# Input-row squares for the first norm shared between ScalarE and GpSimd through idle attention buffers, with later bias-skew traffic and reordered weight splits

A Trainium2 kernel in raw Bass, reviewed for correctness before it was run.

## The reference

~~~python
import functools
import jax, jax.numpy as jnp
from jax import lax
import numpy as np
D_MODEL = 2048
BATCH = 1
SEQ = 512
DEPTH = 1
DEC_BATCH = 1
DEC_SEQ = 32
PAST_LEN = 128
CHUNK = 64
LEFT_CHUNKS = 8
WINDOW = LEFT_CHUNKS * CHUNK
BAND = (LEFT_CHUNKS + 1) * CHUNK
HEAD_DIM = 128
D_A = D_MODEL // 2
N_HEADS_A = D_A // HEAD_DIM
D_M = D_MODEL // 4
N_HEADS_M = D_M // HEAD_DIM
N_MEM = 256
D_RNN = D_MODEL // 4
N_RNN_BLOCKS = 8
RNN_BLOCK = D_RNN // N_RNN_BLOCKS
CONV_B = 4
LRU_C = 8.0
D_FF = 3 * D_MODEL
CONV_F = 3
REL_CLIP = 256
EPS = 1e-6
D_MIX = D_A + D_M + D_RNN
D_IN = 3 * D_A + D_M + 2 * D_RNN
SPLITS = (D_A, 2 * D_A, 3 * D_A, 3 * D_A + D_M, 3 * D_A + D_M + D_RNN)
NEG = -1e30
kernel_name = 'hybrid_stream_chunk_encoder'
def rmsnorm(x, g):
    xf = x.astype(jnp.float32)
    y = xf * lax.rsqrt(jnp.mean(xf * xf, axis=-1, keepdims=True) + EPS)
    return (y * g.astype(jnp.float32)).astype(x.dtype)
def causal_dwconv(x, past, w, b):
    width = w.shape[0]
    t = x.shape[1]
    xp = jnp.concatenate([past, x], axis=1)
    y = b
    for k in range(width):
        y = y + w[k] * xp[:, k:k + t]
    return y, xp[:, -(width - 1):]
def softmax_attend(q, k, v, bias):
    s = jnp.einsum('...qhd,...khd->...hqk', q, k).astype(jnp.float32) * (HEAD_DIM ** -0.5) + bias
    p = jax.nn.softmax(s, axis=-1)
    return jnp.einsum('...hqk,...khd->...qhd', p.astype(v.dtype), v)
def rel_bias(table, dist):
    idx = jnp.clip(dist, -REL_CLIP, REL_CLIP) + REL_CLIP
    return jnp.take(table, idx, axis=1).astype(jnp.float32)
def band_attention_prompt(q, k, v, rel_table):
    b, s, h, dh = q.shape
    nc = s // CHUNK
    pad = ((0, 0), (WINDOW, 0), (0, 0), (0, 0))
    kp = jnp.pad(k, pad)
    vp = jnp.pad(v, pad)
    idx = jnp.arange(nc)[:, None] * CHUNK + jnp.arange(BAND)[None, :]
    kb = kp[:, idx]
    vb = vp[:, idx]
    qb = q.reshape(b, nc, CHUNK, h, dh)
    dist = jnp.arange(CHUNK)[:, None] + WINDOW - jnp.arange(BAND)[None, :]
    valid = jnp.where(idx >= WINDOW, 0.0, NEG).astype(jnp.float32)
    bias = rel_bias(rel_table, dist)[None] + valid[:, None, None, :]
    out = softmax_attend(qb, kb, vb, bias[None])
    return out.reshape(b, s, h, dh)
def band_attention_sample(q, k, v, k_past, v_past, rel_table):
    p_len = k_past.shape[1]
    t = q.shape[1]
    kk = jnp.concatenate([k_past, k], axis=1)
    vv = jnp.concatenate([v_past, v], axis=1)
    dist = (p_len + jnp.arange(t))[:, None] - jnp.arange(p_len + t)[None, :]
    return softmax_attend(q, kk, vv, rel_bias(rel_table, dist)[None])
def memory_kv(mem, g_mem, w_mem_kv, g_k_m):
    b, n, _ = mem.shape
    k, v = jnp.split(rmsnorm(mem, g_mem) @ w_mem_kv, 2, axis=-1)
    k = rmsnorm(k.reshape(b, n, N_HEADS_M, HEAD_DIM), g_k_m)
    return k, v.reshape(b, n, N_HEADS_M, HEAD_DIM)
def _lin_combine(left, right):
    a1, b1 = left
    a2, b2 = right
    return a1 * a2, a2 * b1 + b2
def rg_lru(x, h0, w_a, b_a, w_i, b_i, lam):
    b, t, _ = x.shape
    xb = x.reshape(b, t, N_RNN_BLOCKS, RNN_BLOCK)
    def gate(w, bias):
        z = jnp.einsum('btni,nij->btnj', xb, w).reshape(b, t, D_RNN) + bias
        return jax.nn.sigmoid(z.astype(jnp.float32))
    r = gate(w_a, b_a)
    i = gate(w_i, b_i)
    log_a = -LRU_C * r * jax.nn.softplus(-lam.astype(jnp.float32))
    a = jnp.exp(log_a)
    u = jnp.sqrt(-jnp.expm1(2.0 * log_a)) * (i * x.astype(jnp.float32))
    a_cum, b_cum = lax.associative_scan(_lin_combine, (a, u), axis=1)
    h = a_cum * h0.astype(jnp.float32)[:, None] + b_cum
    return h.astype(x.dtype), h[:, -1].astype(x.dtype)
def trunk_layer(x, attn_a, mem_k, mem_v, b_conv_past, b_h0, f_conv_past,
                g_attn, w_in, g_q_a, g_k_a, g_q_m, conv_b_w, conv_b_b,
                w_rg_a, b_rg_a, w_rg_i, b_rg_i, lru_lambda, w_out,
                g_ffn, w_up, conv_f_w, conv_f_b, w_down):
    b, t, _ = x.shape
    z = rmsnorm(x, g_attn) @ w_in
    q_a, k_a, v_a, q_m, x_b, g_b = jnp.split(z, SPLITS, axis=-1)
    q_a = rmsnorm(q_a.reshape(b, t, N_HEADS_A, HEAD_DIM), g_q_a)
    k_a = rmsnorm(k_a.reshape(b, t, N_HEADS_A, HEAD_DIM), g_k_a)
    v_a = v_a.reshape(b, t, N_HEADS_A, HEAD_DIM)
    o_a = attn_a(q_a, k_a, v_a).reshape(b, t, D_A)
    q_m = rmsnorm(q_m.reshape(b, t, N_HEADS_M, HEAD_DIM), g_q_m)
    o_m = softmax_attend(q_m, mem_k, mem_v, 0.0).reshape(b, t, D_M)
    xc, b_conv_new = causal_dwconv(x_b, b_conv_past, conv_b_w, conv_b_b)
    h, b_h_new = rg_lru(xc, b_h0, w_rg_a, b_rg_a, w_rg_i, b_rg_i, lru_lambda)
    o_b = h * jax.nn.gelu(g_b)
    x = x + jnp.concatenate([o_a, o_m, o_b], axis=-1) @ w_out
    up = rmsnorm(x, g_ffn) @ w_up
    up, f_conv_new = causal_dwconv(up, f_conv_past, conv_f_w, conv_f_b)
    val, gt = jnp.split(up, 2, axis=-1)
    x = x + (jax.nn.gelu(gt) * val) @ w_down
    return x, k_a, v_a, b_conv_new, b_h_new, f_conv_new
def setup_inputs(seed: int = 0) -> dict:
    key = jax.random.key(seed)
    keys = jax.random.split(key, 40)
    counter = [0]
    f32 = jnp.float32
    def nk():
        k = keys[counter[0]]
        counter[0] += 1
        return k
    def nrm(shape, scale=1.0):
        return jax.random.normal(nk(), shape, f32) * scale
    def gain(shape):
        return 1.0 + 0.1 * nrm(shape)
    L = DEPTH
    a_rows = min(WINDOW, PAST_LEN)
    inputs = {
        'x_prompt': nrm((BATCH, SEQ, D_MODEL)),
        'x_sample': nrm((DEC_BATCH, DEC_SEQ, D_MODEL)),
        'cache_a_k': nrm((L, DEC_BATCH, a_rows, N_HEADS_A, HEAD_DIM)),
        'cache_a_v': nrm((L, DEC_BATCH, a_rows, N_HEADS_A, HEAD_DIM)),
        'cache_mem_k': nrm((L, DEC_BATCH, N_MEM, N_HEADS_M, HEAD_DIM)),
        'cache_mem_v': nrm((L, DEC_BATCH, N_MEM, N_HEADS_M, HEAD_DIM)),
        'cache_b_conv': nrm((L, DEC_BATCH, CONV_B - 1, D_RNN)),
        'state_b_h': nrm((L, DEC_BATCH, D_RNN), 0.5),
        'cache_f_conv': nrm((L, DEC_BATCH, CONV_F - 1, 2 * D_FF)),
        'mem_prompt': nrm((BATCH, N_MEM, D_MODEL)),
        'g_attn': gain((L, D_MODEL)),
        'w_in': nrm((L, D_MODEL, D_IN), D_MODEL ** -0.5),
        'g_q_a': gain((L, HEAD_DIM)),
        'g_k_a': gain((L, HEAD_DIM)),
        'rel_table': nrm((L, N_HEADS_A, 2 * REL_CLIP + 1), 0.3),
        'g_q_m': gain((L, HEAD_DIM)),
        'g_k_m': gain((L, HEAD_DIM)),
        'g_mem': gain((L, D_MODEL)),
        'w_mem_kv': nrm((L, D_MODEL, 2 * D_M), D_MODEL ** -0.5),
        'conv_b_w': nrm((L, CONV_B, D_RNN), CONV_B ** -0.5),
        'conv_b_b': nrm((L, D_RNN), 0.02),
        'w_rg_a': nrm((L, N_RNN_BLOCKS, RNN_BLOCK, RNN_BLOCK), RNN_BLOCK ** -0.5),
        'b_rg_a': nrm((L, D_RNN), 0.02),
        'w_rg_i': nrm((L, N_RNN_BLOCKS, RNN_BLOCK, RNN_BLOCK), RNN_BLOCK ** -0.5),
        'b_rg_i': nrm((L, D_RNN), 0.02),
    }
    a0 = jax.random.uniform(nk(), (L, D_RNN), f32, 0.9, 0.999)
    s = a0 ** (1.0 / LRU_C)
    inputs['lru_lambda'] = jnp.log(s) - jnp.log1p(-s)
    inputs['w_out'] = nrm((L, D_MIX, D_MODEL), D_MIX ** -0.5)
    inputs['g_ffn'] = gain((L, D_MODEL))
    inputs['w_up'] = nrm((L, D_MODEL, 2 * D_FF), D_MODEL ** -0.5)
    inputs['conv_f_w'] = nrm((L, CONV_F, 2 * D_FF), CONV_F ** -0.5)
    inputs['conv_f_b'] = nrm((L, 2 * D_FF), 0.02)
    inputs['w_down'] = nrm((L, D_FF, D_MODEL), D_FF ** -0.5)
    return inputs
def reference(x_prompt, x_sample, cache_a_k, cache_a_v, cache_mem_k, cache_mem_v,
              cache_b_conv, state_b_h, cache_f_conv, mem_prompt,
              g_attn, w_in, g_q_a, g_k_a, rel_table, g_q_m, g_k_m, g_mem, w_mem_kv,
              conv_b_w, conv_b_b, w_rg_a, b_rg_a, w_rg_i, b_rg_i, lru_lambda,
              w_out, g_ffn, w_up, conv_f_w, conv_f_b, w_down):
    xp, xs = x_prompt, x_sample
    bp, sp, _ = xp.shape
    keep = min(WINDOW, sp)
    ak_p, av_p, mk_p, mv_p, bc_p, bh_p, fc_p = [], [], [], [], [], [], []
    ak_s, av_s, bc_s, bh_s, fc_s = [], [], [], [], []
    for l in range(DEPTH):
        shared = (g_attn[l], w_in[l], g_q_a[l], g_k_a[l], g_q_m[l], conv_b_w[l], conv_b_b[l],
                  w_rg_a[l], b_rg_a[l], w_rg_i[l], b_rg_i[l], lru_lambda[l], w_out[l],
                  g_ffn[l], w_up[l], conv_f_w[l], conv_f_b[l], w_down[l])
        mem_k, mem_v = memory_kv(mem_prompt, g_mem[l], w_mem_kv[l], g_k_m[l])
        xp, k_a, v_a, bc, bh, fc = trunk_layer(
            xp, functools.partial(band_attention_prompt, rel_table=rel_table[l]),
            mem_k, mem_v,
            jnp.zeros((bp, CONV_B - 1, D_RNN), xp.dtype),
            jnp.zeros((bp, D_RNN), xp.dtype),
            jnp.zeros((bp, CONV_F - 1, 2 * D_FF), xp.dtype),
            *shared)
        ak_p.append(k_a[:, sp - keep:])
        av_p.append(v_a[:, sp - keep:])
        mk_p.append(mem_k)
        mv_p.append(mem_v)
        bc_p.append(bc)
        bh_p.append(bh)
        fc_p.append(fc)
        xs, k_a, v_a, bc, bh, fc = trunk_layer(
            xs, functools.partial(band_attention_sample, k_past=cache_a_k[l],
                                  v_past=cache_a_v[l], rel_table=rel_table[l]),
            cache_mem_k[l], cache_mem_v[l], cache_b_conv[l], state_b_h[l], cache_f_conv[l],
            *shared)
        ak_s.append(k_a)
        av_s.append(v_a)
        bc_s.append(bc)
        bh_s.append(bh)
        fc_s.append(fc)
    return (xp, xs,
            jnp.stack(ak_p), jnp.stack(av_p), jnp.stack(mk_p), jnp.stack(mv_p),
            jnp.stack(bc_p), jnp.stack(bh_p), jnp.stack(fc_p),
            jnp.stack(ak_s), jnp.stack(av_s), jnp.stack(bc_s), jnp.stack(bh_s), jnp.stack(fc_s))
_drawn_inputs = setup_inputs
def setup_inputs(seed=0):
    import zlib
    import numpy as np
    out = dict(_drawn_inputs(seed))
    spreads = {}
    factors = {'g_q_a': 5.729, 'g_q_m': 8.0, 'b_rg_a': 8.0, 'b_rg_i': 8.0, 'conv_f_b': 3.698}
    for name, (base, spread) in spreads.items():
        noise = np.random.default_rng([zlib.crc32(name.encode()), seed]).standard_normal(out[name].shape)
        drawn = base * np.exp(spread * noise) if base else spread * noise
        out[name] = __import__('jax').numpy.asarray(drawn.astype(out[name].dtype))
    for name, factor in factors.items():
        out[name] = (out[name] * factor).astype(out[name].dtype)
    return out
~~~

## The kernel before

This version passed the check below.

Parts that the change does not touch are left out, as marked.

~~~python
from contextlib import ExitStack
import concourse.bass as bass
from concourse import mybir
ALU = mybir.AluOpType
ACT = mybir.ActivationFunctionType
F32 = mybir.dt.float32
F32R = mybir.dt.float32r
P = 128
D = 2048
KT = D // P
SEQ, DEC = 512, 32
ROWS = SEQ + DEC
HALF = ROWS // 2
BODY = SEQ - HALF
N_MEM = 256
HA, HM = 8, 4
D_A, D_M, D_RNN = HA * P, HM * P, 512
RT = D_RNN // P
PAST = 128
D_FF = 6144
FT = D_FF // P
CB, CF = 4, 3
GROUP = 4
NG = FT // GROUP
EPS = 1e-6
MASKED = -1e30
CHUNK = 64
REL = 256
Q_TILES = SEQ // P
TILES = Q_TILES + 1
EXT = 640
PER_H = 3
U_MEM = 0
U_QX = U_MEM + 2 * HM
U_HEAD = U_QX + 2 * HM
U_GB = U_HEAD + 3 * HA
U_OUT = U_GB + RT
U_FF = U_OUT + KT
UP, DOWN = 2 * GROUP, KT * GROUP // 16
FF_PER = UP + DOWN
U_LOOP = U_FF + UP
DOWN_TILES = 16 // GROUP
FF_TILES = UP + KT
U_LAST = U_LOOP + FF_PER * (NG - 1)
PAR = {}
# ... lines 46 to 53 left out
N_PAR = _n
N_MEMROWS = 0
N_MEMK = 1
N_XROWS = N_MEMK + HM
N_QM = N_XROWS + 1
N_HEAD = N_QM + HM
N_X1ROWS = N_HEAD + 2 * HA
W_MEMV = 0
W_M = W_MEMV + HM
PER_M = TILES + 2
W_A = W_M + PER_M * HM
PER_A = 2 + TILES + 2
# ... lines 66 to 78 left out
def encoder(nc, xT, memT, cache_kT, cache_v, cache_mkT, cache_mv, params, rel_table, w_in,
            w_mem_kv, w_rg_a, w_rg_i, w_out, w_up, w_down,
            yT, kT_out, vT_out, mkT_out, mvT_out, b_conv_out, b_h_out, f_conv_out):
    with ExitStack() as ctx:
        def sb(name, shape, dt=F32):
            return ctx.enter_context(nc.sbuf_tensor(name, shape, dt))
        def sem(name):
            return ctx.enter_context(nc.semaphore(name))
        up_w = ROWS + 2 * (CF - 1)
        UP_W = up_w + DEC
# ... lines 89 to 118 left out
        kT = place(at, "kT", [P, ROWS])
        v_rows = place(at, "v_rows", [P, TILES, P])
        prob = [place(at, f"prob{t}", [P, max(t + 1, 2) * P]) for t in range(Q_TILES)]
        prob.append(place(at, "prob_s", [P, N_MEM]))
        probT = place(at, "probT", [P, 10 * P + 2 * DEC])
        bias = place(at, "bias", [P, 2, SEQ])
        past = place(at, "past", [P, 2, 4, P])
        rg = place(at, "rg", [P, 2, RT, P])
        xb = place(at, "xb", [P, ROWS + 2 * (CB - 1)])
        scale_q = place(at, "scale_q", [P, 2])
        lam = place(at, "lam", [P, 7, RT])
# ... lines 130 to 132 left out
        row_inv = place(at, "row_inv", [P, TILES])
        b_last = place(at, "b_last", [P, RT, 2 * (CB - 1)])
        h_last = place(at, "h_last", [P, RT, 2])
        assert overlay + at[0] <= nc.sbuf_top, (at, nc.sbuf_top - overlay)
# ... lines 137 to 141 left out
        sd1 = place(at_ff, "sd1", [P, 2, HALF])
        sum1 = place(at_ff, "sum1", [P, ROWS])
        sq1 = place(at_ff, "sq1", [P, ROWS])
        assert overlay + at_ff[0] <= nc.sbuf_top, (at_ff, nc.sbuf_top - overlay)
        xc, ga, gi, dec, tan = (rows[:, n, :] for n in range(5))
        q_m = [rows[:, 5, :], rows[:, 6, :]]
        sum0, sq0 = qT[:, :], kT[:, :]
        early = [t[:, c, 0:N_MEM] for t in (z, sq, sd) for c in range(2)]
        early += [vT[:, 0:N_MEM], vT[:, N_MEM:2 * N_MEM]]
        spread, table = probT[0:HA, 0:EXT], probT[0:HA, EXT:EXT + 2 * REL + 1]
        slots = [ctx.enter_context(nc.psum_tensor(f"out{n}", [P, 2, 512], F32)) for n in range(4)]
        scores, flip = slots[2][:, 0, :], slots[2][:, 1, :]
        means = slots[3]
        ext_dram = nc.dram_tensor("bias_by_distance", [HA, EXT], F32, kind="Internal")
        skew_dram = nc.dram_tensor("bias_skewed", [HA, P, SEQ], F32, kind="Internal")
        raw_loaded = [sem("raw_loaded0"), sem("raw_loaded1")]
        hi_split = sem("hi_split")
        lo_split = sem("lo_split")
        tile_ready = sem("tile_ready")
# ... lines 161 to 165 left out
        conv_f_in = sem("conv_f_in")
        mem_in = [sem(f"mem_in{n}") for n in range(4)]
        x_in = [sem(f"x_in{n}") for n in range(4)]
        x_again = [sem(f"x_again{n}") for n in range(4)]
        table_in = sem("table_in")
        spread_ready = sem("spread_ready")
        ext_stored = sem("ext_stored")
        skew_stored = sem("skew_stored")
        bias_in = [sem("bias_in0"), sem("bias_in1")]
        bias_masked = sem("bias_masked")
        past_in = [sem("past_in0"), sem("past_in1")]
        rg_zeroed = sem("rg_zeroed")
        gates_in = sem("gates_in")
        consts = sem("consts")
        set_apart = sem("set_apart")
        pool_step = sem("pool_step")
        dve_step = sem("dve_step")
        act_step = sem("act_step")
        mem_squares = sem("mem_squares")
        sums_ready = sem("sums_ready")
        prepared = sem("prepared")
        lam_ready = sem("lam_ready")
        lam_exp = sem("lam_exp")
        squares = sem("squares")
        means_ready = sem("means_ready")
        roots_ready = sem("roots_ready")
        normed = sem("normed")
        scores_ready = sem("scores_ready")
# ... lines 194 to 221 left out
        def col(name, n=0):
            if isinstance(n, int):
                return par[:, PAR[name] + n:PAR[name] + n + 1]
            return par[:, bass.ds(n + PAR[name], 1)]
        def halves(ap):
            return ap.rearrange("p (c n) -> p c n", c=2)
        def k_major(w):
# ... lines 229 to 270 left out
        def _(sp):
# ... lines 272 to 279 left out
                return k_major(w_mem_kv)[:, :, c * P:(c + 1) * P]
            def in_w(c):
                return k_major(w_in)[:, :, bass.ds(c, P)]
            def load_past(a, keys, values):
                n = keys.shape[1] // P
                sp.dma_start(past[:, a % 2, 0:n, :].rearrange("p c n -> p (c n)"),
                             keys).then_inc(past_in[a % 2], 16)
                sp.dma_start(past[:, a % 2, 2:2 + n, :], values).then_inc(past_in[a % 2], 16)
            def m_past(m):
                if m >= 2:
                    sp.wait_ge(flip_ready, flips_before(m - 1))
                load_past(m, cache_mkT[m],
                          cache_mv.rearrange("(c p) h d -> h p c d", p=P)[m])
            def head_loads(h, hr, flips=0, logits=0):
                sp.wait_ge(flip_ready, flips_before(HM + h - 1) + flips)
                if h >= 1:
                    apart(sp, logits)
                    sp.wait_ge(logits_ready, TILES * (HM + h - 1) + logits)
                apart(sp, logits)
                sp.dma_start(bias[:, h % 2, :], skew_dram.ap()[hr] if isinstance(hr, int) else
                             skew_dram.ap()[bass.ds(hr, 1)].rearrange("o p n -> (o p) n")
                             ).then_inc(bias_in[h % 2], 16)
                if isinstance(hr, int):
                    keys, values = cache_kT[hr], cache_v[:, hr, :]
                else:
                    keys = cache_kT[bass.ds(hr, 1)].rearrange("o p n -> (o p) n")
                    values = cache_v[:, bass.ds(hr, 1), :]
                    values = values.rearrange("p o n -> p (o n)")
                load_past(h, keys, values.rearrange("p (c n) -> p c n", c=1))
            def store(dst, h, src, semaphore):
                out = dst[h] if isinstance(h, int) else dst[bass.ds(h, 1)].rearrange("o p n -> (o p) n")
                sp.dma_start(out, src).then_inc(semaphore, 16)
            def store_k(h, hr, more=0):
                sp.wait_ge(normed, N_HEAD + 2 * h + 2 + 2 * more)
                apart(sp, more)
                store(kT_out, hr, kT[:, :], k_out)
# ... lines 316 to 322 left out
            for n in range(4):
                sp.dma_start(rows[:, 4 * n:4 * n + 4, 0:N_MEM],
                             k_major(memT)[:, 4 * n:4 * n + 4, :]).then_inc(mem_in[n], 16)
            load(1, mem_w(1))
            sp.dma_start(table, rel_table).then_inc(table_in, 16)
# ... lines 328 to 330 left out
            sp.wait_ge(spread_ready, 1)
            sp.dma_start(ext_dram.ap(), spread).then_inc(ext_stored, 16)
            sp.wait_ge(xhi, KT)
            sp.wait_ge(xlo, KT)
            sp.wait_ge(sums_ready, 1)
            for n in range(4):
                sp.dma_start(rows[:, 4 * n:4 * n + 4, :],
                             k_major(xT)[:, 4 * n:4 * n + 4, :]).then_inc(x_in[n], 16)
                if n == 1:
                    load(5, mem_w(5))
            sp.wait_ge(rg_zeroed, 1)
            for g, w in enumerate((w_rg_a, w_rg_i)):
                for b in range(2):
                    half = slice(CHUNK * b, CHUNK * (b + 1))
                    sp.dma_start(rg[half, g, :, half],
                                 w.rearrange("(t b) i j -> b i t j", b=2)[b]).then_inc(gates_in, 16)
            sp.wait_ge(ext_stored, 16)
            sp.dma_start(skew_dram.ap(), bass.AP(ext_dram, P - 1, [[EXT, HA], [-1, P], [1, SEQ]])
                         ).then_inc(skew_stored, 16)
            load(6, mem_w(6))
            sp.dma_start(par[:, n_early:], params[:, n_early:]).then_inc(conv_f_in, 16)
            def store_mem_k(n):
                sp.wait_ge(normed, N_MEMK + n + 1)
                sp.dma_start(mkT_out[n], memk[:, n, :]).then_inc(mk_out, 16)
            def store_mem_v(n):
                sp.wait_ge(tile_read, HM + n + 1)
                sp.dma_start(mvT_out[n], vT[:, 0:N_MEM]).then_inc(v_out, 16)
            for n in range(2):
                store_mem_k(n)
            load(7, mem_w(7))
            store_mem_k(2)
            load(U_QX, in_w(3 * D_A))
            load(U_QX + 1, in_w(3 * D_A + D_M))
            store_mem_k(3)
            for n in range(HM):
                store_mem_v(n)
            for m in range(1, HM):
                for n in range(2):
                    load(U_QX + 2 * m + n, in_w(3 * D_A + n * D_M + m * P))
                if m >= 1:
                    m_past(m - 1)
            sp.wait_ge(skew_stored, 16)
            def period(h, hr, i=0):
                u, more = U_HEAD + PER_H * h, 2 * PER_H * i
                load(u, in_w(hr * P), more)
                if h >= 1:
# ... lines 377 to 409 left out
            for n in range(4):
                sp.dma_start(rows[:, 4 * n:4 * n + 4, :],
                             k_major(xT)[:, 4 * n:4 * n + 4, :]).then_inc(x_again[n], 16)
            with sp.Fori(0, 3) as i:
                for n in range(4):
# ... lines 415 to 438 left out
            for a, b in zip(ends, ends[1:]):
                sp.wait_ge(tile_read, tiles_through(U_LAST - 1) + b)
                sp.dma_start(k_major(yT)[:, a:b, :], rows[:, a:b, :]).then_inc(y_out, 16)
            sp.wait_ge(mk_out, 16 * HM)
            sp.wait_ge(k_out, 16 * HA)
            sp.wait_ge(v_out, 16 * (HM + HA))
            sp.wait_ge(small_out, 16 * 3)
            sp.wait_ge(y_out, 16 * (len(ends) - 1))
        @block.gpsimd
        def _(pool):
# ... lines 449 to 457 left out
            nc.gpsimd.memset(rg[:], 0.0).then_inc(rg_zeroed, 1)
            nc.gpsimd.memset(xb[:, 0:CB - 1], 0.0).then_inc(consts, 1)
            def sum_squares(total, square, width, ready, squared=[]):
                for k in range(KT):
                    ready(k)
                    tile = rows[:, k, 0:width]
                    if k == 0:
                        chain.link(nc.gpsimd.tensor_tensor(total[:, 0:width], tile, tile, ALU.mult))
                        continue
                    if k < KT - len(squared):
                        term = square[:, 0:width]
                        chain.link(nc.gpsimd.tensor_tensor(term, tile, tile, ALU.mult))
                    else:
                        term = squared[k - KT]
                    add = nc.gpsimd.tensor_tensor(total[:, 0:width], total[:, 0:width], term, ALU.add)
                    if k < KT - 1:
                        chain.link(add)
                add.then_inc(sums_ready, 1)
            def mem_ready(k):
                if k < KT - len(early):
                    pool.wait_ge(mem_in[k // 4], 16)
                else:
                    pool.wait_ge(mem_squares, k - (KT - len(early)) + 1)
            sum_squares(sum0, sq0, N_MEM, mem_ready, early)
            pool.wait_ge(sums_ready, 1)
            pool.wait_ge(means_ready, N_MEMROWS + 1)
            sum_squares(sum0, sq0, ROWS, lambda k: pool.wait_ge(x_in[k // 4], 16))
            def mask(h, i=0):
                pool.wait_ge(bias_in[h % 2], 16 * (h // 2 + 1) + 16 * i)
                apart(pool, i)
                nc.gpsimd.memset(bias[0:CHUNK, h % 2, SEQ - CHUNK:SEQ], MASKED).then_inc(bias_masked, 1)
            mask(0)
            with pool.Fori(0, 3) as i:
                mask(1, i)
                mask(2, i)
            mask(HA - 1)
            pool.wait_ge(flip_read, flips_before(HM + HA))
            pool.wait_ge(mixed, RT)
            pool.wait_ge(k_out, 16 * HA)
            pool.wait_ge(v_out, 16 * (HM + HA))
            pool.wait_ge(xlo, 4 * KT)
            sum_squares(sum1, sq1, ROWS, lambda k: pool.wait_ge(tile_read, U_OUT + k + 1))
            for n in range(2):
                nc.gpsimd.memset(upb[n][:, 0:CF - 1], 0.0).then_inc(edges, 1)
        @block.scalar
        def _(act):
            def hi(u, more=0, tiles=0):
                if u:
                    act.wait_ge(hi_split, u + more)
# ... lines 507 to 509 left out
                nc.scalar.copy(wh[:, u % 2, :], raw[:, u % 2, :]).then_inc(hi_split, 1)
            def split_rows(gain, first, end, ready, at=11, between=None, tiles=range(KT)):
                for k in tiles:
                    ready(k)
                    src, dst = rows[:, k, first:end], xh[:, k, first:end]
                    if gain is None:
                        nc.scalar.copy(dst, src).then_inc(xhi, 1)
# ... lines 517 to 520 left out
            def square(n, u, more=0, tiles=0, width=ROWS):
                act.wait_ge(tile_read, u + 1 + tiles)
                act.wait_ge(means_ready, n + more)
                src, dst = (z[:], sq[:]) if width == ROWS else (z[:, 0, 0:width], sq[:, 0, 0:width])
                nc.scalar.activation(dst, src, ACT.Square).then_inc(squares, 1)
            def root(n, more=0, width=ROWS, out=sd):
                act.wait_ge(means_ready, n + 1 + more)
# ... lines 528 to 531 left out
                else:
                    dst, src = out[:, 0, 0:width], means[:, 0, 0:width]
                nc.scalar.activation(dst, src, ACT.Sqrt, bias=eps[:]).then_inc(roots_ready, 1)
            def exps(a, t, more=0):
                act.wait_ge(logits_ready, TILES * a + t + 1 + TILES * more)
# ... lines 537 to 553 left out
            def read_v(h, s, more=0):
# ... lines 555 to 558 left out
                else:
                    nc.scalar.copy(v_rows[0:DEC, Q_TILES, :], flip[0:DEC, 0:P]).then_inc(flip_read, 1)
            def read_output(a, s, slot, more=0):
                w = flips_before(a + 1) - 2 + s
# ... lines 563 to 576 left out
            def band_head(h, hr, beat, i=0):
# ... lines 578 to 584 left out
                if beat < TILES:
                    exps(a, beat, 2 * i)
            def recurrence(j, beat, last=False):
                if (beat == 2) != last:
                    return
                if beat == 0:
                    act.wait_ge(xb_ready, j + 1)
                    w, b = col("conv_b_w", (CB - 1) * RT + j), col("conv_b_b", j)
                    chain.link(nc.scalar.activation(xc[:, 0:SEQ], xb[:, CB - 1:CB - 1 + SEQ],
                                                    ACT.Identity, bias=b, scale=w))
                    at = SEQ + 2 * (CB - 1)
                    nc.scalar.activation(xc[:, SEQ:ROWS], xb[:, at:at + DEC], ACT.Identity,
                                         bias=b, scale=w).then_inc(b_tap, 1)
                if beat in (2, 3):
                    n = beat - 2
                    act.wait_ge(gate_ready, 2 * j + n + 1)
                    nc.scalar.activation(halves((ga, gi)[n]), means[:, :, 0:HALF], ACT.Sigmoid,
                                         bias=col(("b_rg_a", "b_rg_i")[n], j)).then_inc(gate_open, 1)
                if beat == 4:
                    act.wait_ge(lam_ready, 1)
# ... lines 605 to 608 left out
                if beat == 5:
                    act.wait_ge(ratio_ready, j + 1)
                    nc.scalar.activation(tan, tan, ACT.Sqrt, bias=zero[:]).then_inc(scale_ready, 1)
            def head_norm(beat, h, q_or_k, i=0):
                n = N_HEAD + 2 * h + q_or_k
                if beat == 0:
                    square(n, U_HEAD + PER_H * h + q_or_k, 4 * i, 2 * PER_H * i)
                else:
                    root(n, 4 * i)
            chain = Chain(act, act_step)
            act.wait_ge(consts, 6)
            act.wait_ge(params_in, 16)
            act.wait_ge(prepared, 1)
            nc.scalar.activation(lam[:, 1, :], lam[:, 0, :], ACT.Exp, scale=-1.0).then_inc(lam_exp, 1)
            hi(0)
            split_rows("g_mem", 0, N_MEM, lambda k: act.wait_ge(mem_in[k // 4], 16), 7, lambda: hi(1))
            for n, term in enumerate(early):
                nc.scalar.activation(term, rows[:, KT - len(early) + n, 0:N_MEM], ACT.Square
                                     ).then_inc(mem_squares, 1)
            def x_ready(k):
                act.wait_ge(x_in[k // 4], 16)
            hi(2)
            hi(3)
            root(N_MEMROWS, width=N_MEM)
            for u in range(3, U_QX):
                if u <= 6:
                    square(N_MEMK + u - 3, u - 3, width=N_MEM)
                hi(u + 1)
                for what, n in mem_steps(u):
                    if what == "k":
                        root(N_MEMK + n, width=N_MEM)
                    else:
                        act.wait_ge(flip_ready, n + 1)
                        nc.scalar.copy(memv[:, n], flip[:, 0:N_MEM].rearrange("p (c n) -> p c n", c=2)
                                       ).then_inc(flip_read, 1)
                split_rows("g_attn", N_MEM, ROWS, x_ready, tiles=x_early(u))
            def x_again_ready(k):
                if k == 0:
                    act.wait_ge(rows_used, 1)
                if k == KT // 2:
                    act.wait_ge(tile_ready, U_QX)
            split_rows("g_attn", 0, N_MEM, x_again_ready, 11, lambda: hi(U_QX + 1))
            act.wait_ge(flip_ready, HM)
            nc.scalar.copy(memv[:, HM - 1], flip[:, 0:N_MEM].rearrange("p (c n) -> p c n", c=2)
                           ).then_inc(flip_read, 1)
            for m in range(HM):
                u = U_QX + 2 * m
                if m >= 1:
                    hi(u + 1)
                    for beat in range(4):
                        if beat == 0 and m >= 2:
                            memory_head(m - 2, 8)
                        recurrence(m - 1, beat)
                        memory_head(m - 1, beat)
                        recurrence(m - 1, beat, True)
                hi(u + 2)
                if m == 0:
                    root(N_XROWS)
                square(N_QM + m, u)
                for beat in range(4, 8):
                    if beat == 5:
                        root(N_QM + m)
                    if m >= 1:
                        recurrence(m - 1, beat)
                        memory_head(m - 1, beat)
            for beat in range(12):
                if beat % 4 == 0:
                    hi(U_HEAD + 1 + beat // 4)
                if beat == 0:
                    memory_head(HM - 2, 8)
                if beat in (4, 8):
                    head_norm(0, 0, beat // 4 - 1)
                if beat in (5, 9):
                    head_norm(1, 0, beat // 4 - 1)
                if beat < 9:
                    recurrence(HM - 1, beat)
                    memory_head(HM - 1, beat)
                    recurrence(HM - 1, beat, True)
            def period(h, hr, i=0):
                u, more = U_HEAD + PER_H * h, 2 * PER_H * i
                for beat in range(12):
                    if beat % 4 == 0:
                        hi(u + 1 + beat // 4, more, more)
                    if beat in (4, 8):
                        head_norm(0, h, beat // 4 - 1, i)
                    if beat in (5, 9):
                        head_norm(1, h, beat // 4 - 1, i)
                    band_head(h - 1, hr - 1, beat, i)
            period(1, 1)
            with act.Fori(0, 3) as i:
                chain.enter(i, 2)
                period(2, 2 * i + 2, i)
                period(3, 2 * i + 3, i)
                chain.leave(3)
# ... lines 703 to 705 left out
            for beat in range(12):
                if beat % 4 == 0:
                    hi(U_GB + 1 + beat // 4)
                band_head(HA - 1, HA - 1, beat)
                if beat in (7, 11):
                    gelu_gate(beat // 4 - 1)
            hi(U_OUT)
            gelu_gate(2)
            def o_ready(k):
# ... lines 715 to 720 left out
                if k >= HA + HM:
                    act.wait_ge(mixed, k - HA - HM + 1)
            split_rows(None, 0, ROWS, o_ready, 11, lambda: hi(U_OUT + 1))
            for n in range(1, 4):
                hi(U_OUT + n + 1)
# ... lines 726 to 787 left out
        def _(dve):
            chain = Chain(dve, dve_step)
            link = chain.link
            def lo(u, more=0):
                if u:
                    dve.wait_ge(lo_split, u + more)
                dve.wait_ge(hi_split, u + 1 + more)
                nc.vector.tensor_tensor(wl[:, u % 2, :], raw[:, u % 2, :],
                                        wh[:, u % 2, :].bitcast(F32), ALU.subtract).then_inc(lo_split, 1)
            def split_rows(count, gain, first, end, at=11, between=None, tiles=range(KT)):
                for k in tiles:
                    dve.wait_ge(xhi, count + k + 1)
# ... lines 800 to 808 left out
            def psum(t):
                if t < U_QX:
                    return mem_bank(t)
                return slots[t % 2][:, :, 0:HALF]
            def read_z(u, n, more=0, norms=0, width=ROWS):
                dve.wait_ge(normed, n + norms)
                dve.wait_ge(tile_ready, u + 1 + more)
# ... lines 816 to 872 left out
            def head(a, beat, more=0):
                if beat < TILES:
                    logits(a, beat, more)
                if 1 <= beat <= TILES:
                    probs(a, beat - 1, more)
            def recurrence(j, beat):
                def tap(k):
                    return col("conv_b_w", k * RT + j)
# ... lines 881 to 917 left out
                if beat == 6:
                    dve.wait_ge(scale_ready, j + 1)
                    link(nc.vector.tensor_tensor(gi, gi, tan, ALU.mult))
                    out = rows[:, HA + HM + j, :]
                    nc.vector.tensor_tensor_scan(out[:, 0:SEQ], dec[:, 0:SEQ], gi[:, 0:SEQ], 0.0,
                                                 ALU.mult, ALU.add)
# ... lines 924 to 929 left out
            v = nc.vector
            raw_lam = par[:, PAR["lam"]:PAR["lam"] + RT]
            L = [lam[:, n, :] for n in range(7)]
            link(v.tensor_scalar(L[2], raw_lam, -1.0, None, ALU.mult))
            link(v.tensor_tensor(L[0], L[2], raw_lam, ALU.max))
            v.tensor_scalar(L[2], L[2], 0.0, None, ALU.max)
            v.tensor_scalar(scale_q[:, 0:1], col("g_q_a"), P ** -0.5, None, ALU.mult)
            v.tensor_scalar(scale_q[:, 1:2], col("g_q_m"), P ** -0.5, None, ALU.mult).then_inc(prepared, 1)
            lo(0)
            split_rows(0, "g_mem", 0, N_MEM, 7, lambda: lo(1))
            dve.wait_ge(lam_exp, 1)
            link(v.tensor_scalar(L[3], L[1], 2.0, None, ALU.add))
            link(v.reciprocal(L[3], L[3]))
            link(v.tensor_tensor(L[4], L[1], L[3], ALU.mult))
            link(v.tensor_tensor(L[5], L[4], L[4], ALU.mult))
            link(v.tensor_scalar(L[3], L[5], 1.0 / 15, 1.0 / 13, ALU.mult, ALU.add))
            for n in (11, 9, 7, 5, 3, 1):
                link(v.tensor_tensor(L[3], L[3], L[5], ALU.mult))
                link(v.tensor_scalar(L[3], L[3], 1.0 / n, None, ALU.add))
# ... lines 949 to 954 left out
            v.tensor_copy(spread[:, 0:flat], table[:, 2 * REL:2 * REL + 1].to_broadcast([HA, flat]))
            v.tensor_copy(spread[:, flat:EXT], table[:, 2 * REL:2 * REL - (EXT - flat):-1]
                          ).then_inc(spread_ready, 1)
            lo(2)
            lo(3)
            row_factor(N_MEMROWS, sd, N_MEM)
            for u in range(3, U_QX):
                for step, (what, n) in enumerate(mem_steps(u)):
                    if what == "k":
                        read_z(n, N_MEMK + n, width=N_MEM)
                    else:
                        read_v(HM + n, n, width=N_MEM)
                    if step == 0:
                        lo(u + 1)
                    if what == "k":
                        normalise(N_MEMK + n, memk[:, n, :], col("g_k_m"), width=N_MEM)
                split_rows(KT, "g_attn", N_MEM, ROWS, tiles=x_early(u))
            read_v(U_QX - 1, HM - 1, width=N_MEM)
            split_rows(2 * KT, "g_attn", 0, N_MEM, 11, lambda: lo(U_QX + 1))
            for m in range(HM):
                u = U_QX + 2 * m
                if m >= 1:
                    lo(u + 1)
                    for beat in range(4):
                        recurrence(m - 1, beat)
                        head(m - 1, beat)
                lo(u + 2)
                if m == 0:
                    row_factor(N_XROWS, sd)
                read_z(u, N_QM + m)
                for beat in range(4, 8):
                    if beat == 6:
                        normalise(N_QM + m, q_m[m % 2], scale_q[:, 1:2])
                    if m >= 1:
                        recurrence(m - 1, beat)
                        head(m - 1, beat)
            def period(h, i=0):
                u, more, a = U_HEAD + PER_H * h, 2 * PER_H * i, HM + h - 1
                for beat in range(12):
                    if beat % 4 == 0:
                        lo(u + 1 + beat // 4, more)
                    if beat == 0 and h >= 1:
                        read_v(u - 1, HM + h - 1, more, 2 * i)
                    if beat in (4, 8):
                        read_z(u + beat // 4 - 1, N_HEAD + 2 * h + beat // 4 - 1, more, 4 * i)
                    if beat == 6:
                        dve.wait_ge(scores_ready, TILES * (a + 1) + 2 * TILES * i)
                        normalise(N_HEAD + 2 * h, qT[:, :], scale_q[:, 0:1], 4 * i)
                    if beat == 10:
                        if h >= 1:
                            dve.wait_ge(k_out, 16 * h + 32 * i)
                        normalise(N_HEAD + 2 * h + 1, kT[:, :], col("g_k_a"), 4 * i)
                    if h == 0:
                        recurrence(HM - 1, beat)
                    head(a, beat, 2 * i)
            period(0)
            period(1)
            with dve.Fori(0, 3) as i:
                chain.enter(i, 24)
                period(2, i)
                period(3, i)
                chain.leave(3)
            def read_g(j):
# ... lines 1018 to 1022 left out
            def mix_g(j):
                dve.wait_ge(g_gelu, j + 1)
                out = halves(rows[:, HA + HM + j, :])
                v.tensor_tensor(out, z[:], out, ALU.mult).then_inc(mixed, 1)
                dve.wait_ge(mixed, j + 1)
            for beat in range(12):
                if beat % 4 == 0:
                    lo(U_GB + 1 + beat // 4)
                if beat == 0:
                    read_v(U_GB - 1, HM + HA - 1)
# ... lines 1033 to 1035 left out
                if beat in (7, 11):
                    mix_g(beat // 4 - 1)
            lo(U_OUT)
            read_g(2)
            mix_g(2)
            def last_gate():
                read_g(3)
                mix_g(3)
            split_rows(3 * KT, None, 0, ROWS, KT // 2 - 1, last_gate, range(KT // 2))
            split_rows(3 * KT, None, 0, ROWS, 11, lambda: lo(U_OUT + 1), range(KT // 2, KT))
            def add_mix(m, mm, more=0):
                t = U_OUT + m
                dve.wait_ge(tile_ready, t + 1 + more)
                if isinstance(mm, int):
                    x = halves(rows[:, mm, :])
                else:
                    x = rows[:, bass.ds(mm, 1), :].rearrange("p o (c n) -> p (o c) n", c=2)
                v.tensor_tensor(x, psum(t), x, ALU.add).then_inc(tile_read, 1)
            for n in range(4):
                dve.wait_ge(x_again[n], 16)
            for m in range(3):
                lo(U_OUT + m + 2)
                add_mix(m, m)
            with dve.Fori(0, 3) as i:
                for n in range(4):
                    lo(U_OUT + 5 + n, 4 * i)
                    add_mix(3 + n, 4 * i + 3 + n, 4 * i)
            split_rows(4 * KT, "g_ffn", 0, ROWS, tiles=range(KT // 2))
            add_mix(KT - 1, KT - 1)
            dve.wait_ge(tile_read, U_FF)
            split_rows(4 * KT, "g_ffn", 0, ROWS, 11, lambda: lo(U_FF + 1), range(KT // 2, KT))
            row_factor(N_X1ROWS, sd1)
            dve.wait_ge(conv_f_in, 16)
            dve.wait_ge(edges, 2)
            def up_tile(g, i, gr, t, unit, held):
# ... lines 1071 to 1084 left out
                n = 2 * tile + PAR["past_f"]
                past_f = par[:, n:n + 2] if isinstance(tile, int) else par[:, bass.ds(n, 2)]
                v.tensor_copy(buf[:, CF - 1 + SEQ:2 * (CF - 1) + SEQ], past_f)
                kept = f_last[:, tile, :] if isinstance(tile, int) else \
                    f_last[:, bass.ds(tile, 1), :].rearrange("p o n -> p (o n)")
                lasts = buf[:, SEQ:].rearrange("p (c n) -> p c n", c=2)[:, :, 0:CF - 1]
                v.tensor_copy(kept.rearrange("p (c n) -> p c n", c=2), lasts).then_inc(up_ready, 1)
# ... lines 1092 to 1143 left out
        def _(pe):
            mm = nc.tensor.matmul
            def products(out, weights, high, low, first, last):
# ... lines 1147 to 1152 left out
                return ins
            def unit(u, between=lambda beat: None, more=0, first=None, width=ROWS, tiles=None, bank=None,
                     stage_ends=False):
                pe.wait_ge(lo_split, u + 1 + more)
# ... lines 1157 to 1178 left out
            def mean(n, matrix, square, more=0, width=ROWS):
# ... lines 1180 to 1188 left out
                ins.then_inc(means_ready, 1)
            def flat(ap):
                return ap.rearrange("p c n -> p (c n)")
            def head_mean(n, count, more=0, width=ROWS):
# ... lines 1193 to 1296 left out
            def mem_between(u):
                def between(beat):
                    if u == 2 and beat == 1:
                        pe.wait_ge(sums_ready, 1)
                        mean(N_MEMROWS, mean_rows, sum0, width=N_MEM)
                    for n, (what, m) in enumerate(mem_steps(u)):
# ... lines 1303 to 1313 left out
            for m in range(HM):
# ... lines 1315 to 1325 left out
                def x_b_between(beat, m=m):
                    if m == 0 and beat == 0:
                        pe.wait_ge(sums_ready, 2)
                        mean(N_XROWS, mean_rows, sum0)
                    if beat == (1 if m else 3):
# ... lines 1331 to 1386 left out
            def feed(g0, i=0):
                u = U_FF if g0 == 0 else U_LOOP
                for pos, (kind, j, _) in enumerate(ff_order(g0)):
# ... lines 1390 to 1397 left out
                    def between(beat, t=t):
                        if t == U_FF and beat == 3:
                            pe.wait_ge(sums_ready, 3)
                            mean(N_X1ROWS, mean_rows, sum1)
                    unit(u + pos, between, FF_PER * i, first=4 * KT if t == U_FF else None,
# ... lines 1403 to 1422 left out
_INS = ["xT", "memT", "cache_kT", "cache_v", "cache_mkT", "cache_mv", "params", "rel_table",
        "w_in", "w_mem_kv", "w_rg_a", "w_rg_i", "w_out", "w_up", "w_down"]
_OUTS = [("yT", (D, ROWS)), ("kT", (HA, P, ROWS)), ("vT", (HA, P, ROWS)), ("mkT", (HM, P, N_MEM)),
         ("mvT", (HM, P, N_MEM)), ("b_conv", (P, RT, 2 * (CB - 1))), ("b_h", (P, RT, 2)),
         ("f_conv", (P, 2 * FT, 4))]
def kernel(**inputs):
# ... lines 1429 to 1433 left out
    def tiles(x):
        x = x.reshape(*x.shape[:-1], x.shape[-1] // P, P)
        return np.moveaxis(x, -1, 0).reshape(P, -1)
    def past(x):
        x = x.reshape(x.shape[0], -1, P)
        return x.transpose(2, 1, 0).reshape(P, -1)
# ... lines 1440 to 1458 left out
    for name in _INS:
        x = np.ascontiguousarray(laid[name])
        arrays[f"in_{name}"] = x
        args.append(nc.dram_tensor(f"in_{name}", x.shape, mb.dt.from_np(x.dtype),
                                   kind="ExternalInput").ap())
    for name, shape in _OUTS:
        args.append(nc.dram_tensor(f"out_{name}", shape, mb.dt.from_np(np.dtype(np.float32)),
# ... lines 1466 to 1483 left out
~~~

## The change

The sum of squares over the x rows on GpSimd is shortened: ScalarE squares the last four row tiles into `bias`, `past`, `v_rows` and `xb`, which are idle at that point, and GpSimd only adds them. The bias-skew DMA moves behind the memory stores so that it no longer delays weight loads. PSUM evacuations, squares and the recurrence are issued ahead of the weight splits `hi` and `lo`, and the first three residual adds wait only for the group of x rows they need. The arithmetic is meant to stay the same.

~~~diff
--- before.py
+++ after.py
@@ -147,8 +147,11 @@
         q_m = [rows[:, 5, :], rows[:, 6, :]]
         sum0, sq0 = qT[:, :], kT[:, :]
         early = [t[:, c, 0:N_MEM] for t in (z, sq, sd) for c in range(2)]
         early += [vT[:, 0:N_MEM], vT[:, N_MEM:2 * N_MEM]]
+        early_x = [bias[:].rearrange("p c n -> p (c n)"), past[:].rearrange("p a c n -> p (a c n)"),
+                   v_rows[:].rearrange("p t n -> p (t n)"), xb[:, CB - 1:]]
+        early_x = [t[:, 0:ROWS] for t in early_x]
         spread, table = probT[0:HA, 0:EXT], probT[0:HA, EXT:EXT + 2 * REL + 1]
         slots = [ctx.enter_context(nc.psum_tensor(f"out{n}", [P, 2, 512], F32)) for n in range(4)]
         scores, flip = slots[2][:, 0, :], slots[2][:, 1, :]
         means = slots[3]
@@ -180,9 +183,9 @@
         set_apart = sem("set_apart")
         pool_step = sem("pool_step")
         dve_step = sem("dve_step")
         act_step = sem("act_step")
-        mem_squares = sem("mem_squares")
+        row_squares = sem("row_squares")
         sums_ready = sem("sums_ready")
         prepared = sem("prepared")
         lam_ready = sem("lam_ready")
         lam_exp = sem("lam_exp")
@@ -285,8 +288,10 @@
                 sp.dma_start(past[:, a % 2, 0:n, :].rearrange("p c n -> p (c n)"),
                              keys).then_inc(past_in[a % 2], 16)
                 sp.dma_start(past[:, a % 2, 2:2 + n, :], values).then_inc(past_in[a % 2], 16)
             def m_past(m):
+                if m == 0:
+                    sp.wait_ge(sums_ready, 2)
                 if m >= 2:
                     sp.wait_ge(flip_ready, flips_before(m - 1))
                 load_past(m, cache_mkT[m],
                           cache_mv.rearrange("(c p) h d -> h p c d", p=P)[m])
@@ -343,11 +348,8 @@
                 for b in range(2):
                     half = slice(CHUNK * b, CHUNK * (b + 1))
                     sp.dma_start(rg[half, g, :, half],
                                  w.rearrange("(t b) i j -> b i t j", b=2)[b]).then_inc(gates_in, 16)
-            sp.wait_ge(ext_stored, 16)
-            sp.dma_start(skew_dram.ap(), bass.AP(ext_dram, P - 1, [[EXT, HA], [-1, P], [1, SEQ]])
-                         ).then_inc(skew_stored, 16)
             load(6, mem_w(6))
             sp.dma_start(par[:, n_early:], params[:, n_early:]).then_inc(conv_f_in, 16)
             def store_mem_k(n):
                 sp.wait_ge(normed, N_MEMK + n + 1)
@@ -363,8 +365,11 @@
             load(U_QX + 1, in_w(3 * D_A + D_M))
             store_mem_k(3)
             for n in range(HM):
                 store_mem_v(n)
+            sp.wait_ge(ext_stored, 16)
+            sp.dma_start(skew_dram.ap(), bass.AP(ext_dram, P - 1, [[EXT, HA], [-1, P], [1, SEQ]])
+                         ).then_inc(skew_stored, 16)
             for m in range(1, HM):
                 for n in range(2):
                     load(U_QX + 2 * m + n, in_w(3 * D_A + n * D_M + m * P))
                 if m >= 1:
@@ -476,13 +481,18 @@
             def mem_ready(k):
                 if k < KT - len(early):
                     pool.wait_ge(mem_in[k // 4], 16)
                 else:
-                    pool.wait_ge(mem_squares, k - (KT - len(early)) + 1)
+                    pool.wait_ge(row_squares, k - (KT - len(early)) + 1)
             sum_squares(sum0, sq0, N_MEM, mem_ready, early)
             pool.wait_ge(sums_ready, 1)
             pool.wait_ge(means_ready, N_MEMROWS + 1)
-            sum_squares(sum0, sq0, ROWS, lambda k: pool.wait_ge(x_in[k // 4], 16))
+            def x_ready(k):
+                if k < KT - len(early_x):
+                    pool.wait_ge(x_in[k // 4], 16)
+                else:
+                    pool.wait_ge(row_squares, len(early) + k - (KT - len(early_x)) + 1)
+            sum_squares(sum0, sq0, ROWS, x_ready, early_x)
             def mask(h, i=0):
                 pool.wait_ge(bias_in[h % 2], 16 * (h // 2 + 1) + 16 * i)
                 apart(pool, i)
                 nc.gpsimd.memset(bias[0:CHUNK, h % 2, SEQ - CHUNK:SEQ], MASKED).then_inc(bias_masked, 1)
@@ -620,12 +630,13 @@
             act.wait_ge(params_in, 16)
             act.wait_ge(prepared, 1)
             nc.scalar.activation(lam[:, 1, :], lam[:, 0, :], ACT.Exp, scale=-1.0).then_inc(lam_exp, 1)
             hi(0)
-            split_rows("g_mem", 0, N_MEM, lambda k: act.wait_ge(mem_in[k // 4], 16), 7, lambda: hi(1))
+            split_rows("g_mem", 0, N_MEM, lambda k: act.wait_ge(mem_in[k // 4], 16))
+            hi(1)
             for n, term in enumerate(early):
                 nc.scalar.activation(term, rows[:, KT - len(early) + n, 0:N_MEM], ACT.Square
-                                     ).then_inc(mem_squares, 1)
+                                     ).then_inc(row_squares, 1)
             def x_ready(k):
                 act.wait_ge(x_in[k // 4], 16)
             hi(2)
             hi(3)
@@ -641,8 +652,11 @@
                         act.wait_ge(flip_ready, n + 1)
                         nc.scalar.copy(memv[:, n], flip[:, 0:N_MEM].rearrange("p (c n) -> p c n", c=2)
                                        ).then_inc(flip_read, 1)
                 split_rows("g_attn", N_MEM, ROWS, x_ready, tiles=x_early(u))
+            for n, term in enumerate(early_x):
+                nc.scalar.activation(term, rows[:, KT - len(early_x) + n, :], ACT.Square
+                                     ).then_inc(row_squares, 1)
             def x_again_ready(k):
                 if k == 0:
                     act.wait_ge(rows_used, 1)
                 if k == KT // 2:
@@ -660,25 +674,27 @@
                             memory_head(m - 2, 8)
                         recurrence(m - 1, beat)
                         memory_head(m - 1, beat)
                         recurrence(m - 1, beat, True)
-                hi(u + 2)
                 if m == 0:
+                    hi(u + 2)
                     root(N_XROWS)
                 square(N_QM + m, u)
+                if m >= 1:
+                    hi(u + 2)
                 for beat in range(4, 8):
                     if beat == 5:
                         root(N_QM + m)
                     if m >= 1:
                         recurrence(m - 1, beat)
                         memory_head(m - 1, beat)
             for beat in range(12):
+                if beat in (4, 8):
+                    head_norm(0, 0, beat // 4 - 1)
                 if beat % 4 == 0:
                     hi(U_HEAD + 1 + beat // 4)
                 if beat == 0:
                     memory_head(HM - 2, 8)
-                if beat in (4, 8):
-                    head_norm(0, 0, beat // 4 - 1)
                 if beat in (5, 9):
                     head_norm(1, 0, beat // 4 - 1)
                 if beat < 9:
                     recurrence(HM - 1, beat)
@@ -686,12 +702,12 @@
                     recurrence(HM - 1, beat, True)
             def period(h, hr, i=0):
                 u, more = U_HEAD + PER_H * h, 2 * PER_H * i
                 for beat in range(12):
+                    if beat in (4, 8):
+                        head_norm(0, h, beat // 4 - 1, i)
                     if beat % 4 == 0:
                         hi(u + 1 + beat // 4, more, more)
-                    if beat in (4, 8):
-                        head_norm(0, h, beat // 4 - 1, i)
                     if beat in (5, 9):
                         head_norm(1, h, beat // 4 - 1, i)
                     band_head(h - 1, hr - 1, beat, i)
             period(1, 1)
@@ -935,9 +951,10 @@
             v.tensor_scalar(L[2], L[2], 0.0, None, ALU.max)
             v.tensor_scalar(scale_q[:, 0:1], col("g_q_a"), P ** -0.5, None, ALU.mult)
             v.tensor_scalar(scale_q[:, 1:2], col("g_q_m"), P ** -0.5, None, ALU.mult).then_inc(prepared, 1)
             lo(0)
-            split_rows(0, "g_mem", 0, N_MEM, 7, lambda: lo(1))
+            split_rows(0, "g_mem", 0, N_MEM)
+            lo(1)
             dve.wait_ge(lam_exp, 1)
             link(v.tensor_scalar(L[3], L[1], 2.0, None, ALU.add))
             link(v.reciprocal(L[3], L[3]))
             link(v.tensor_tensor(L[4], L[1], L[3], ALU.mult))
@@ -973,16 +990,19 @@
             split_rows(2 * KT, "g_attn", 0, N_MEM, 11, lambda: lo(U_QX + 1))
             for m in range(HM):
                 u = U_QX + 2 * m
                 if m >= 1:
-                    lo(u + 1)
                     for beat in range(4):
                         recurrence(m - 1, beat)
+                        if beat == 0:
+                            lo(u + 1)
                         head(m - 1, beat)
-                lo(u + 2)
                 if m == 0:
+                    lo(u + 2)
                     row_factor(N_XROWS, sd)
                 read_z(u, N_QM + m)
+                if m >= 1:
+                    lo(u + 2)
                 for beat in range(4, 8):
                     if beat == 6:
                         normalise(N_QM + m, q_m[m % 2], scale_q[:, 1:2])
                     if m >= 1:
@@ -990,23 +1010,23 @@
                         head(m - 1, beat)
             def period(h, i=0):
                 u, more, a = U_HEAD + PER_H * h, 2 * PER_H * i, HM + h - 1
                 for beat in range(12):
+                    if beat in (4, 8):
+                        read_z(u + beat // 4 - 1, N_HEAD + 2 * h + beat // 4 - 1, more, 4 * i)
+                    if h == 0:
+                        recurrence(HM - 1, beat)
                     if beat % 4 == 0:
                         lo(u + 1 + beat // 4, more)
                     if beat == 0 and h >= 1:
                         read_v(u - 1, HM + h - 1, more, 2 * i)
-                    if beat in (4, 8):
-                        read_z(u + beat // 4 - 1, N_HEAD + 2 * h + beat // 4 - 1, more, 4 * i)
                     if beat == 6:
                         dve.wait_ge(scores_ready, TILES * (a + 1) + 2 * TILES * i)
                         normalise(N_HEAD + 2 * h, qT[:, :], scale_q[:, 0:1], 4 * i)
                     if beat == 10:
                         if h >= 1:
                             dve.wait_ge(k_out, 16 * h + 32 * i)
                         normalise(N_HEAD + 2 * h + 1, kT[:, :], col("g_k_a"), 4 * i)
-                    if h == 0:
-                        recurrence(HM - 1, beat)
                     head(a, beat, 2 * i)
             period(0)
             period(1)
             with dve.Fori(0, 3) as i:
@@ -1050,13 +1070,15 @@
                     x = halves(rows[:, mm, :])
                 else:
                     x = rows[:, bass.ds(mm, 1), :].rearrange("p o (c n) -> p (o c) n", c=2)
                 v.tensor_tensor(x, psum(t), x, ALU.add).then_inc(tile_read, 1)
-            for n in range(4):
-                dve.wait_ge(x_again[n], 16)
             for m in range(3):
                 lo(U_OUT + m + 2)
+                if m == 0:
+                    dve.wait_ge(x_again[0], 16)
                 add_mix(m, m)
+            for n in range(1, 4):
+                dve.wait_ge(x_again[n], 16)
             with dve.Fori(0, 3) as i:
                 for n in range(4):
                     lo(U_OUT + 5 + n, 4 * i)
                     add_mix(3 + n, 4 * i + 3 + n, 4 * i)
~~~

## The check

The check is the build for the chip, then a run in the instruction-level simulator with its race detector on. The run must end, and the outputs must be finite and agree with the reference within bounds. The ways it can end:

A. it passes
B. a data race: two accesses to the same memory (SBUF, PSUM or DRAM) that nothing orders, a PSUM bank conflict among them
C. a semaphore race: a wait that different increments can meet, or an increment or clear that is not ordered with a wait and can change what the wait sees
D. deadlock or hang: instructions wait on each other for ever, whether the build finds the cycle, the simulator stops, or the run times out
E. NaN or inf turns up in an output or on the way
F. wrong values: finite, but they differ from the reference by more than the check allows
G. a read of memory that was never written or still holds another tile's data, or an access out of bounds
H. the build refuses the kernel: no space, an operand or instruction that the hardware rules do not allow, or a check of the builder such as low-precision accumulation
I. the chip stops the program with an error

## The review, before the run

**Scratch aliases (`early_x`).** Each view must hold `ROWS` = 544 columns. `bias` has 1024, `past` 1024, `v_rows` 640, and `xb[:, CB - 1:]` has 547. The `xb` view covers columns 3..546, so the zero pad `xb[:, 0:CB-1]` survives. ScalarE writes all 544 columns, so GpSimd reads no unwritten bytes.

**ScalarE to GpSimd.** `early` has 8 terms and `early_x` has 4, so `row_squares` ends at 12. The x waits are `8 + k - 12 + 1`, giving 9..12 for k = 12..15. Only ScalarE increments it, in order. Rows 12..15 are in SBUF by then, because the `x_early` splits already waited for `x_in[3]`. GpSimd no longer reads those rows.

**Reuse of the four scratch buffers.** All GpSimd adds are chained, and the last one raises `sums_ready` to 2.
- `past`: the view spills 32 columns into slot 1. Both `m_past(0)` and `m_past(1)` follow `sp.wait_ge(sums_ready, 2)`.
- `bias`: `head_loads` comes later on the same SP stream.
- `v_rows`: ScalarE rewrites it after `root(N_XROWS)`, which waits for the PE mean, which waits for `sums_ready` 2.
- `xb`: VectorE writes it in `recurrence(0, 0)`, after `row_factor(N_XROWS, sd)` on the same chain.
- Rows 12..15, which ScalarE reads, are rewritten by the scans only after that chain as well.

**The new SP wait.** Before `m_past(0)`, SP has issued loads through `U_QX + 3`. These need `lo(U_QX + 1)`, which sits in the x_again split. ScalarE finishes its squares before that split, and no earlier ScalarE work needs `sums_ready` 2. No cycle.

**Skew DMA moved.** The `ext_stored` wait also protected `spread`, which lies in `probT`. It now precedes `load(U_QX + 2)`. The first `probT` write belongs to memory head 0 at m = 1. By then ScalarE has done `hi(U_QX + 2)` and VectorE `lo(U_QX + 2)`, both downstream of that load. `skew_stored` is still awaited before any bias load.

**`hi(1)`/`lo(1)` after the memory split.** The split needs only `mem_in`, so PE waiting longer for unit 1 blocks nobody upstream.

**Squares and evacuations before splits.** For m >= 1 and for beats 4 and 8, VectorE does `read_z(u)` then `lo(u + 2)`. ScalarE does `square(u)` then `hi(u + 2)`. `lo` needs `hi`, `hi` follows `square`, and `square` needs `read_z`, which now comes first. Swapping ScalarE alone would have deadlocked; both are swapped. At m = 0 both keep the old order. `tile_read` increments stay in unit order.

**Recurrence before `lo`.** `recurrence(m - 1, 0)` needs unit u-1, while `lo(u + 1)` feeds only unit u+1. ScalarE's matching beat needs `hi(u + 1)` but not `lo(u + 1)`. In `period(0)`, beat 4 may wait for ScalarE's beat 3; that does not need `lo(U_HEAD + 2)`. Beat 6 opens with the `scale_ready` wait, so moving `normalise` behind it removes no needed fence. Read-after-write between beats is carried by ScalarE handshakes such as `xb_ready`/`b_tap`. The link counts inside the Fori bodies are unchanged, because the recurrence runs only for h = 0.

**Residual adds.** `add_mix(0..2)` reads rows 0..2, all in `x_again[0]`. The other three waits precede the loop that touches rows 3..14. DMAs still in flight write rows 4..15, which are disjoint.

**Numerics.** Four squares move from a GpSimd multiply to ACT `Square`, as the memory path already does. The order of adds is unchanged.

Least trust: the reordered VectorE recurrence in `period(0)`, since parts of its body are not visible and an implicit dependence on the old position of `lo` could hide there.

A 84%, B 6%, C 1%, D 5%, E 1%, F 1%, G 1%, H 1%, I 0%.

Forecast: A

## The result

The version passed the check.

## An earlier try

An earlier version of this change failed with a data race:

~~~text
RaceCondition: Single-core race (core 0)
WRITE(past_67) without proper synchronization with prior op READ(past_67) which is Pool instruction #61, but this WRITE is only synchronized with Pool instructions through #36. The current op is SDMA packets on HWDGE queue of SP (qSPDynamicHW) engines 0,1,2,3,4,5,6,7,8,9,10,11,12,13,14,15 (#37 on engine 0).
Prior Instruction I-802 :  PL TensorTensor wait:S[row_squares]>=10 out=[dt.float32@qT_57_set:[[544, 128], [1, 544]]] in=[dt.float32@qT_57_set:[[544, 128], [1, 544]], dt.float32@past_67_set:[[1024, 128], [1, 544]]] op=AluOpType.add  update:S[pool_step]++1
Current Instruction I-161 :  SP DMACopy out=[dt.float32@past_67_set:[[1024, 128], [1, 256]]] in=[dt.float32@in_cache_mkT_set:[[256, 128], [1, 256]]] queue=qSPDynamicHW mode=Copy oob_is_err=True cce_op=AluOpType.bypass single_packet=False ant_dge_precooked=True  update:S[past_in0]+=16
~~~

From that version to this one:

~~~diff
--- before.py
+++ after.py
@@ -283,18 +283,20 @@
                 return k_major(w_mem_kv)[:, :, c * P:(c + 1) * P]
             def in_w(c):
                 return k_major(w_in)[:, :, bass.ds(c, P)]
             def load_past(a, keys, values):
                 n = keys.shape[1] // P
                 sp.dma_start(past[:, a % 2, 0:n, :].rearrange("p c n -> p (c n)"),
                              keys).then_inc(past_in[a % 2], 16)
                 sp.dma_start(past[:, a % 2, 2:2 + n, :], values).then_inc(past_in[a % 2], 16)
             def m_past(m):
+                if m == 0:
+                    sp.wait_ge(sums_ready, 2)
                 if m >= 2:
                     sp.wait_ge(flip_ready, flips_before(m - 1))
                 load_past(m, cache_mkT[m],
                           cache_mv.rearrange("(c p) h d -> h p c d", p=P)[m])
             def head_loads(h, hr, flips=0, logits=0):
                 sp.wait_ge(flip_ready, flips_before(HM + h - 1) + flips)
                 if h >= 1:
                     apart(sp, logits)
                     sp.wait_ge(logits_ready, TILES * (HM + h - 1) + logits)
~~~

## Why

**The first load into `past`.** This is the place the runs decide. `early_x[1]` is the first 544 columns of `past`. ScalarE fills it, and GpSimd adds it at k = 13, where the wait is 8 + 13 - 12 + 1 = 10. That is the `S[row_squares]>=10` in the tool message.

In the earlier try, `m_past(0)` issued its load with nothing between it and that read. The detector says the write was ordered with Pool only through #36. The k = 13 add is the 25th compute instruction of the x sum: one for k = 0, two each for k = 1 to 11, one each for 12 and 13. If standalone waits are not numbered, the x sum starts at #37, and #36 is the last add of the memory sum. That fits SP's older line `sp.wait_ge(sums_ready, 1)`.

The two added lines, `if m == 0:` and `sp.wait_ge(sums_ready, 2)`, order the load behind the whole x sum. The final add raises the count to 2, and the adds before it are chained. The view covers 32 columns of slot 1 as well; `m_past(1)` follows on the same SP stream.

**The other three buffers.**
- `bias` is loaded by `head_loads`, which comes after that wait on SP.
- `v_rows` is rewritten by ScalarE only after `root(N_XROWS)`. That root needs the PE mean, and PE first does `pe.wait_ge(sums_ready, 2)`.
- `xb` is refilled in the recurrence, which on VectorE follows `row_factor(N_XROWS, sd)`. The body that writes it is left out.

**The new wait closes no cycle.** Before `m_past(0)`, SP issues `load(U_QX + 2)` and `load(U_QX + 3)`. ScalarE's `early_x` squares come before its x-again split and `hi(U_QX + 1)`. So GpSimd can finish the x sum without anything SP issues after the wait. Putting the wait ahead of loads that ScalarE needs to reach those squares would have closed a cycle (not run).

**Moved weight splits.** For m >= 1, VectorE now runs `read_z(u, N_QM + m)` and then `lo(u + 2)`. ScalarE runs `square(N_QM + m, u)` and then `hi(u + 2)`. Suppose only ScalarE had been changed. On VectorE `lo(u + 2)` would stand before `read_z`; on ScalarE `square` would stand before `hi(u + 2)`. VectorE's `lo` would wait for `hi_split`, held behind `square`, and `square` would wait for `tile_read`, held behind `lo`. Neither would move (not run). Beats 4 and 8 follow the same rule and were also moved on both engines.

**The skew DMA.** `spread` lies in `probT`, so `sp.wait_ge(ext_stored, 16)` also guards that buffer against later writes. In its new place it still precedes `load(U_QX + 2)`. ScalarE needs that load for `hi(U_QX + 2)` before it reaches the first memory head. `sp.wait_ge(skew_stored, 16)` still stands before the head periods.

**Residual adds.** `add_mix` for m = 0 to 2 touches rows 0 to 2, and `x_again[0]` covers rows 0 to 3. The waits for the other three groups stand before the loop, which reaches rows 3 to 14.

**What is not settled.** The runs isolate only the `past` wait. The other orders are read from the code, and several bodies (`load`, `hi`, parts of `recurrence`, the `probT` writer) are left out. Nothing shows whether the version is faster.

## On a chip

The pass leaves open whether any time is gained on a chip and the exact rounding of the four squares that moved to ScalarE. The Trainium skill's page "ScalarE: Activation LUTs" says that engine evaluates functions from tables and gives square a 1 ULP budget as the target for generating its table, which is not a measured error. A visible difference is unlikely, but no chip run is shown.

## The review in hindsight

The review was right, and the deciding step was on `past`: "the view spills 32 columns into slot 1. Both `m_past(0)` and `m_past(1)` follow `sp.wait_ge(sums_ready, 2)`." The earlier try lacked exactly that wait and raced on that buffer. The review also checked that the new wait closes no cycle, and that `square`/`hi` and `read_z`/`lo` moved together.

Its least trusted point was the reordered recurrence in `period(0)`, because lines were hidden there. That was a fair choice, and the runs do not test that reorder by itself. The step the runs do test is the first load into `past`: before this change `m_past` itself had no wait for m = 0 and 1, so the order of that load after GpSimd's read of the borrowed buffer rested on the new wait.

## What to carry to other kernels

When an idle buffer is lent out as scratch, look up its first ordinary writer. That first fill may have no wait, because nothing used the buffer earlier, and it now has to be ordered after every scratch access, by a new wait where no existing chain of waits does it. Measure the flattened view against the buffer's slots, since it may reach into the next slot and bind a second writer. A wait on an earlier value of the same semaphore, here `sums_ready` at 1, does not cover the later reads.
